# A change to a kernel

A Trainium2 kernel in raw Bass. Each change is traced through the code before it is run; then its result is given, and at the end why.

## The inputs

From the reference program:

~~~python
D_MODEL = 1024
BATCH = 1
SEQ = 256
DEPTH = 2
MEM_LEN = 256
EPS = 1e-6
N_EVEN = (DEPTH + 1) // 2
N_ODD = DEPTH // 2
MLSTM_HEADS = 4
MLSTM_DQK = 64
MLSTM_DV = 128
MLSTM_CHUNK = 64
GATE_SOFTCAP = 15.0
SB_HEADS = 4
SB_DH = 128
SB_BLOCK = 128
GDN_HEADS = 8
GDN_DK = 128
GDN_DV = 128
GDN_CONV = 4
GDN_CHUNK = 64
XA_HEADS = 4
XA_DH = D_MODEL // XA_HEADS
D_FF = 4 * D_MODEL
ML_QK = MLSTM_HEADS * MLSTM_DQK
ML_V = MLSTM_HEADS * MLSTM_DV
SB_W = SB_HEADS * SB_DH
AB_SIZES = (ML_QK, ML_QK, ML_V, ML_V, MLSTM_HEADS, MLSTM_HEADS, SB_W, SB_W, SB_W)
AB_IN = sum(AB_SIZES)
AB_OUT = ML_V + SB_W
GDN_QK = GDN_HEADS * GDN_DK
GDN_VW = GDN_HEADS * GDN_DV
GDN_CONV_CH = 2 * GDN_QK + GDN_VW
C_SIZES = (GDN_CONV_CH, GDN_VW, GDN_HEADS, GDN_HEADS)
C_IN = sum(C_SIZES)
HEAD_DIM = 64
ROPE_DIM = HEAD_DIM // 4
ROPE_THETA = 500000.0
N_FOX_HEADS = 8
N_DSA_HEADS = 8
N_MOBA_HEADS = D_MODEL // HEAD_DIM
DSA_KV_RANK = 128
DSA_NOPE_DIM = HEAD_DIM - ROPE_DIM
DSA_V_DIM = HEAD_DIM
def setup_inputs(seed=0):
    out = dict(first_inputs(seed))
    for name, value in second_inputs(seed + 1).items():
        if name != "x":
            out[name + "_2"] = value
    return out
def setup_inputs(seed=0):
    import zlib
    import numpy as np
    out = dict(_drawn_inputs(seed))
    spreads = {}
    factors = {'ab_b_i': 8.0,
     'ab_head_gain': 5.139,
     'c_head_gain': 6.787,
     'xa_norm': 8.0,
     'mem_norm': 8.0,
     'attn_norm_2': 5.035,
     'ffn_norm_2': 4.976,
     'final_norm_2': 2.839,
     'g_ckv_2': 8.0,
     'conv_b_2': 8.0}
    for name, (base, spread) in spreads.items():
        noise = np.random.default_rng([zlib.crc32(name.encode()), seed]).standard_normal(out[name].shape)
        drawn = base * np.exp(spread * noise) if base else spread * noise
        out[name] = jnp.asarray(drawn.astype(out[name].dtype))
    for name, factor in factors.items():
        out[name] = (out[name] * factor).astype(out[name].dtype)
    return out
~~~

## The kernel

This version passes the check below. Parts that the changes do not touch are left out, as marked.

~~~python
from contextlib import ExitStack
import numpy as np
import concourse.bass as bass
from concourse import mybir
F32 = mybir.dt.float32
F32R = mybir.dt.float32r
I32 = mybir.dt.int32
ACT = mybir.ActivationFunctionType
ALU = mybir.AluOpType
AX = mybir.AxisListType.X
P = 128
T = 256
TT = T // P
D = 1024
C = D // P
EPS = 1e-6
BIG = 1e30
TURN = (6.28125, 0.0019350051879882812, 3.0199159819656787e-07)
PI_IN = 3.1415925
PANEL = 8
RING = 6
LEAD = 3
BANKS = 4
ML_H, SB_H, GD_H, XA_H, FOX_H, DSA_H, IDX_H, MOBA_H = 4, 4, 8, 4, 8, 8, 4, 16
FF = 4096
FF2 = 2816
FF2_C = FF2 // P
TOPK = 64
LEVELS = 7
def stream_plan():
    plan = []
    def add(name, k, m):
        plan.append((name, k * m // (P * P * PANEL)))
    add("ab_in", D, 3 * D); add("xk0", D, D); add("ab_out", D, D)
    for l in range(2):
# ... lines 36 to 45 left out
N_PANELS = sum(n for _, n in stream_plan())
FIRST = {}
for _name, _n in stream_plan():
    FIRST[_name] = FIRST.get("end", 0)
    FIRST["end"] = FIRST[_name] + _n
CONSTS = {}
def _const_columns():
    at = 0
    for name, n in (("inv_freq", 1), ("eps", 1), ("zero", 1), ("ones", T), ("ident", P),
                    ("tri", P), ("rot", P), ("causal", TT * T),
                    ("causal_t", TT * T), ("strict_t", TT * T), ("strict01_t", TT * T), ("levels_t", LEVELS * P),
                    ("sel", 8 * P)):
        CONSTS[name] = (at, n)
        at += n
    return at
N_CONST = _const_columns()
SMALLS = {}
def _small_columns():
    at = 0
    for name, n in (("mix_norm", 2 * C), ("xa_norm", 2 * C), ("mem_norm", C), ("mlp_norm", 2 * C), ("final_norm", C),
                    ("attn_norm_2", 2 * C), ("ffn_norm_2", 2 * C), ("final_norm_2", C), ("ab_head_gain", ML_H),
                    ("c_head_gain", 1), ("c_conv_w", 24 * 4), ("conv_w_2", 2 * FF2_C * 3), ("conv_b_2", 2 * FF2_C),
                    ("g_ckv_2", 1), ("ab_b_i", 1), ("ab_b_f", 1), ("c_a_log", 1), ("c_dt_bias", 1), ("b_fox_f_2", 1),
                    ("w_if", C * 8), ("w_ba", C * 16), ("w_fi", C * 12), ("w_uk_2", DSA_H * 64), ("w_uv_2", DSA_H * 64)):
        SMALLS[name] = (at, n)
        at += n
    return at
N_SMALL = _small_columns()
class Counts:
    def __init__(self, eng, sems):
        self.eng, self.sems, self.seen = eng, sems, {}
    def expect(self, name, n=1):
        self.seen[name] = self.seen.get(name, 0) + n
        return self.seen[name]
    def more(self, name, n=1):
        self.eng.wait_ge(self.sems(name), self.expect(name, n))
def build_program(nc, panels, consts_in, smalls_in, x_in, mem_in, pos_in, out):
    with ExitStack() as ctx:
        def sb(name, shape, dt=F32):
            return ctx.enter_context(nc.sbuf_tensor(name, shape, dt))
        sems = {}
        def sem(name):
            if name not in sems:
                sems[name] = ctx.enter_context(nc.semaphore(name))
            return sems[name]
        def sb_over(name, over, shape, dt, over_dt):
            with nc.sbuf_tensor(over, shape, over_dt) as other:
                pass
            return sb(name, shape, dt), other
        ring_hi = sb("ring_hi", [P, RING, PANEL * P], F32R)
        ring, ring_lo = sb_over("ring", "ring_lo", [P, RING, PANEL * P], F32, F32R)
        consts = sb("consts", [P, N_CONST])
        smalls = sb("smalls", [P, N_SMALL])
# ... lines 99 to 105 left out
        WORK = 17208
# ... lines 107 to 111 left out
        ps_act = ctx.enter_context(nc.psum_tensor("ps_act", [P, BANKS, 2 * T], F32))
        ps_dve = ctx.enter_context(nc.psum_tensor("ps_dve", [P, BANKS, 2 * T], F32))
        panel_here = [sem(f"panel_here{i}") for i in range(RING)]
        def const(name, rows=P):
            at, n = CONSTS[name]
            return consts[0:rows, at:at + n]
        def small(name, rows=P):
            at, n = SMALLS[name]
            return smalls[0:rows, at:at + n]
# ... lines 121 to 123 left out
        def area(at, *shape, of=None):
            n = int(np.prod(shape))
            assert at + n <= WORK, (at, shape)
            v = (of or work)[:, at:at + n]
            if len(shape) == 2:
                return v.rearrange("p (a b) -> p a b", b=shape[1])
            if len(shape) == 3:
                return v.rearrange("p (a b c) -> p a b c", b=shape[1], c=shape[2])
            return v
        def pair(ap):
            return ap.rearrange("p (a b) -> p a b", b=T)
        def spread_rows(ap):
            return ap.rearrange("p (a b) -> p a b", a=1).broadcast_to((ap.shape[0], 2, ap.shape[1]))
        def plain(ap):
            return ap.bitcast(F32)
        SM = WORK - 8 * 512 - 48
# ... lines 140 to 158 left out
        HALF = GD_H // 2
# ... lines 160 to 172 left out
        EV_IQ, EV_IK, EV_KR, EV_CKV, EV_DQ, EV_FQ, EV_FK = 0, 2, 3, 4, 5, 9, 13
# ... lines 174 to 187 left out
        AT = WORK - 3 * 1024 - 2 * 768 - 2 * T - 48
# ... lines 189 to 201 left out
        angle = area(0, 4, T)
        block = ctx.enter_context(nc.Block())
        @block.sync
        def _(sp):
            first = CONSTS["ident"][0]
# ... lines 207 to 209 left out
            sp.dma_start(smalls[:, :], smalls_in).then_inc(sem("smalls_here"), 16)
            for s in range(RING):
                if s == 3:
                    sp.dma_start(consts[:, first:], consts_in[:, first:]).then_inc(sem("consts_here"), 16)
                sp.dma_start(ring[:, s, :], panels[s]).then_inc(panel_here[s], 16)
            sp.dma_start(memn[:, :, :], mem_in).then_inc(sem("memory_here"), 16)
            rounds = N_PANELS // RING
            with sp.Fori(1, rounds) as r:
                for s in range(RING):
                    sp.wait_ge(sem("panels_used"), r * RING + (s + 1 - RING))
                    sp.dma_start(ring[:, s, :], panels[r * RING + s]).then_inc(panel_here[s], 16)
            for n in range(rounds * RING, N_PANELS):
                sp.wait_ge(sem("panels_used"), n + 1 - RING)
                sp.dma_start(ring[:, n % RING, :], panels[n]).then_inc(panel_here[n % RING], 16)
            sp.wait_ge(sem("renewed"), 2 * C)
            sp.dma_start(out, xT[:, :, :]).then_inc(sem("stored"), 16)
            sp.wait_ge(sem("stored"), 16)
        @block.gpsimd
        def _(pool):
            def low_part(s, n):
                pool.wait_ge(sem("hi_made"), n + 1)
                pool.tensor_tensor(ring_lo[:, s, :], ring[:, s, :], plain(ring_hi[:, s, :]),
                                   ALU.subtract).then_inc(sem("lo_made"), 1)
            rounds = N_PANELS // RING
            with pool.Fori(0, rounds) as r:
                for s in range(RING):
                    low_part(s, r * RING + s)
            for n in range(rounds * RING, N_PANELS):
                low_part(n % RING, n)
        hidden_from = {}
        @block.tensor
        def _(pe):
            told = Counts(pe, sem)
            state = {"head": 0, "block": 0, "used": 0, "act": 0, "dve": 0}
            owner = {"act": [], "dve": []}
            def bank(who, freed_by):
                n = state[who]
                state[who] += 1
                if n >= BANKS:
                    name, value = owner[who][n - BANKS]
                    pe.wait_ge(sem(name), value)
                owner[who].append((freed_by, told.expect(freed_by)))
                return (ps_act if who == "act" else ps_dve)[:, n % BANKS, :]
            def mm(o, lhsT, rhs, start, stop, full=None):
                ins = pe.matmul(o, lhsT, rhs, start=start, stop=stop, skip_group_check=True)
                mark(ins, full)
            def mark(ins, full):
                if full:
                    ins.then_inc(sem(f"{full}_full"), 1)
                elif state["used"]:
                    ins.then_inc(sem("panels_used"), 1)
                    state["used"] -= 1
            def flip(o, a, full=None):
                mark(pe.transpose(o, a, ident[0:a.shape[0], 0:a.shape[0]]), full)
            def weights():
                n, b = divmod(state["block"], PANEL)
                if b == 0:
                    pe.wait_ge(sem("lo_made"), n + 1)
                state["block"] += 1
                return n % RING, slice(b * P, (b + 1) * P), b == PANEL - 1
            def product(o, w, x, start, stop, full, used=0):
                mm(o, w[0], x[0], start, False)
                mm(o, w[0], x[1], False, False)
                state["used"] += used
                mm(o, w[1], x[0], False, stop, full)
            def project(who, freed_by, src, k_chunks, m_tiles, need=None, skip=(), then=None, after=None):
                for m0 in range(0, m_tiles, 2):
                    o = bank(who, freed_by)
                    for m in range(m0, m0 + 2):
                        for k in range(k_chunks):
                            if need and m == 0:
                                need(k)
                            s, cols, ends = weights()
                            if m in skip:
                                state["used"] += ends
                                continue
                            last = k == k_chunks - 1 and (m == m0 + 1 or m + 1 in skip)
                            product(o[:, (m - m0) * T:(m - m0 + 1) * T], (ring_hi[:, s, cols], ring_lo[:, s, cols]),
                                    (src[0][:, k, :], src[1][:, k, :]), k == 0, k == k_chunks - 1,
                                    who if last else None, ends)
                    if then and m0 == 0:
                        then()
                    if after:
                        after(m0 // 2)
            def project_tokens(who, freed_by, src, n_banks):
                for p in range(n_banks):
                    o = bank(who, freed_by)
                    n = state["block"] // PANEL
                    pe.wait_ge(sem("lo_made"), n + 2)
                    state["block"] += 2 * PANEL
                    s = n % RING
                    hi, lo = (r[:, s:s + 2, :].rearrange("p m (k c) -> p m k c", c=P) for r in (ring_hi, ring_lo))
                    for t in range(TT):
                        for k in range(C):
                            end = t == TT - 1 and k == C - 1
                            ts = slice(t * P, (t + 1) * P)
                            a, b = src[0][:, k, ts], src[1][:, k, ts]
                            product(o[:, t * T:(t + 1) * T], (a, b), (hi[:, :, k, :], lo[:, :, k, :]), k == 0,
                                    k == C - 1, who if end else None, 2 if end else 0)
            def narrow(o, w, src, lo, hi, who=None):
                for k in range(C):
                    mm(o, w[:, k, lo:hi], src[:, k, :], k == 0, k == C - 1, who if k == C - 1 else None)
            def norm_sums(added=0):
                o = bank("act", "rstd")
                chunks = ([0, 1] if added else []) + list(range(2 * added, C))
                for k in chunks:
                    if k == 0 and added:
                        told.more("squares_added")
                    elif k % 2 == 0:
                        told.more("squared")
                    mm(o[:, 0:T], ones, sq[:, k, :], k == 0, k == chunks[-1], "act" if k == chunks[-1] else None)
            def pairs_of(name):
                def need(k):
                    if k % 2 == 0:
                        told.more(name)
                return need
            x_parts, mix_parts = (x_hi, x_lo), (mix_hi, mix_lo)
            def softmax_heads(heads, scores, values):
                at = {}
                for s in range(heads + 3):
                    if s < heads:
                        scores(s, bank("dve", "smax"))
                    if 2 <= s < heads + 2:
                        h = s - 2
                        o = bank("act", "act_out")
                        at[h] = told.seen["act_out"]
                        told.more("pnorm")
                        blocks = [(k, t, k * T + t * P) for k in range(2) for t in range(2)]
                        for n, (k, t, to) in enumerate(blocks):
                            flip(o[:, to:to + P], probs_sb[h % 3][:, t, k * P:(k + 1) * P],
                                 "act" if n == len(blocks) - 1 else None)
                    if s >= 3:
                        h = s - 3
                        pe.wait_ge(sem("act_out"), at[h])
                        o = bank("act", "mix_out")
                        parts = values(h)
                        p = probs_t[h % 2]
                        for n, (to, v) in enumerate(parts):
                            last = "act" if n == len(parts) - 1 else None
                            mm(o[:, to:to + T], v(0), p[:, 0:T], True, False)
                            mm(o[:, to:to + T], v(1), p[:, T:2 * T], False, True, last)
            def out_project():
                project("dve", "resid", mix_parts, C, 8, need=pairs_of("mix_parts"))
            def attend(name, pairs, keys, values, bias=None):
                at = {}
                feats = told.seen.get("mix_lo", 0)
                for s in range(pairs + 4):
                    if s < pairs:
# ... lines 358 to 361 left out
                        for t in range(TT):
                            n = (t + 1) * P
                            for i in range(2):
                                q, k = keys(s, slice(64 * i, 64 * i + 64))
                                mm(o[i][:, t * T:t * T + n], q[:, t * P:(t + 1) * P], k[:, 0:n], not bias, True,
                                   "dve" if t else None)
                    if 2 <= s < pairs + 2:
# ... lines 369 to 375 left out
                    if 3 <= s < pairs + 3:
# ... lines 377 to 379 left out
                        for i in range(2):
# ... lines 381 to 383 left out
                            a = o[:, (2 + i) * 65:(2 + i) * 65 + 65]
                            mm(a, pt[:, P:T], v[0], True, False)
                            mm(a, pt[:, T:T + P], v[1], False, True, "dve" if i else None)
                    if s >= 4:
                        p = s - 4
                        pe.wait_ge(sem("head_scaled"), told.seen["head_scaled"] - min(1, pairs + 3 - s))
                        head_cols[name, p] = state["act"] % BANKS
                        o = bank("act", "mix_lo")
# ... lines 392 to 394 left out
            def out_project_chunks(feats):
                project("dve", "resid", mix_parts, C, 8, need=lambda k: pe.wait_ge(sem("mix_lo"), feats + k + 1))
            def memory_keys(after=None):
                project("act", "mem_keys", x_parts, C, 8, need=pairs_of("mem_parts"), after=after)
            def xa():
                project_tokens("act", "mem_values", x_parts, 2)
                norm_sums(added=4)
                project_tokens("act", "mem_values", x_parts, 2)
                project("act", "act_out", x_parts, C, 8, need=pairs_of("normed"))
                pe.wait_ge(sem("act_out"), told.seen["act_out"])
                def scores(h, o):
                    for t in range(TT):
                        for c in range(2):
                            mm(o[:, t * T:(t + 1) * T], xq[:, 2 * h + c, t * P:(t + 1) * P], xk[:, 2 * h + c, :],
                               c == 0, c == 1, "dve" if t and c else None)
                def values(h):
                    return [(c * T, lambda k, c=c: xv[:, k, h * T + c * P:h * T + (c + 1) * P])
                            for c in range(2)]
                softmax_heads(XA_H, scores, values)
                out_project()
            def mlp(l):
                hidden_from[f"w1_{l}"] = state["dve"] % BANKS
                project("dve", "hidden", x_parts, C, FF // P, need=pairs_of("stream_parts"),
                        then=lambda: norm_sums(added=4))
                at = told.seen["hidden"] - FF // P // 2
                project("dve", "resid", (h_hi, h_lo), FF // P, C,
                        need=lambda k: pe.wait_ge(sem("hidden"), at + k // 2 + 1) if k % 2 == 0 else None)
            def ffn(l):
                hidden_from[f"up{l}"] = state["dve"] % BANKS
                project("dve", "ff_hidden", x_parts, C, 2 * FF2_C, need=pairs_of("stream_parts"),
                        then=lambda: norm_sums(added=4))
                at = told.seen["ff_hidden"] - FF2_C
                project("dve", "resid", (f_hi, f_lo), FF2_C, C,
                        need=lambda k: pe.wait_ge(sem("ff_hidden"), at + k + 1))
            def rotate(raw, at, made="act_out"):
                pe.wait_ge(sem(made), at)
                mm(bank("dve", "roped"), rot, raw, True, True, "dve")
            pe.wait_ge(sem("smalls_here"), 48)
            norm_sums()
            def gates_ab():
                o = bank("dve", "gate_sums")
                w_if = small("w_if").rearrange("p (k c) -> p k c", k=C)
                narrow(o[0:ML_H, 0:T], w_if, sq, 0, 4)
                narrow(o[0:ML_H, T:2 * T], w_if, sq, 4, 8, who="dve")
            project("act", "act_out", x_parts, C, 8, need=pairs_of("normed"), then=gates_ab)
            project_tokens("act", "act_out", x_parts, 2)
            def ml_rows(h):
                mm(bank("dve", "ml_d"), sel[0:ML_H, h, :], ab_rows[0:ML_H, 1:3, :], True, True, "dve")
            def ml_scores(h):
                o = bank("dve", "ml_p")
                r = slice(64 * (h % 2), 64 * (h % 2) + 64)
                for j in range(2):
                    mm(o[:, j * T:(j + 1) * T], ml_k[r, h // 2, j * P:(j + 1) * P], ml_q[r, h // 2, :],
                       True, True, "dve" if j else None)
            def ml_out(h):
                pe.wait_ge(sem("ml_p"), h + 1)
                o = bank("dve", "ml_h")
                for j in range(2):
                    mm(o[:, 0:T], ml_v[:, j, h * P:(h + 1) * P], ml_p[h % 2][:, j, :], j == 0, j == 1)
                for j in range(2):
                    mm(o[:, T:2 * T], ones, ml_p[h % 2][:, j, :], j == 0, j == 1, "dve" if j else None)
            def sb_scores(h):
                o = bank("act", "sb_z")
                for j in range(2):
                    mm(o[:, j * T:(j + 1) * T], sb_k[:, h, j * P:(j + 1) * P], sb_q[:, h, :], True, True,
                       "act" if j else None)
            def sb_sums(h):
                told.more("sb_s")
                o = bank("dve", "sb_arg")
                mm(o[:, 0:T], tri, sb_s[h % 2][:, 0, :], True, False)
                mm(o[:, 0:T], ones, sb_s[h % 2][:, 1, :], False, True)
                mm(o[:, T:2 * T], tri, sb_s[h % 2][:, 1, :], True, True, "dve")
            def sb_out(h):
                told.more("sb_w")
                o = bank("act", "mix_out")
                for j in range(2):
                    mm(o[:, 0:T], sb_v[:, j, h * P:(h + 1) * P], sb_z[h % 2][:, j, :], j == 0, j == 1,
                       "act" if j else None)
            def mlstm_products(s):
                if s in (2, 3):
                    project_tokens("act", "act_out", x_parts, 1)
                else:
                    project("act", "act_out", x_parts, C, 2)
# ... lines 478 to 493 left out
            told.more("gate_rows")
            o = bank("dve", "cols")
            for t in range(TT):
                flip(o[:, 4 * t:4 * t + 4], ab_rows[0:ML_H, 0, t * P:(t + 1) * P], "dve" if t == 1 else None)
# ... lines 498 to 505 left out
            def mlstm_norms(i):
                for g in range(2 if i == 1 else 0):
                    told.more("squared")
                    mm(bank("act", "rstd"), ones, sq[:, 2 * g:2 * g + 2, :], True, True, "act")
            memory_keys(mlstm_norms)
            project("dve", "resid", mix_parts, C, 8,
                    need=lambda k: told.more("mix_parts", 3 if k == 0 else 1) if k in (0, 2) else None)
            xa()
            mlp(0)
            norm_sums(added=3)
            def gates_c():
                o = bank("dve", "gate_sums")
                w_ba = small("w_ba").rearrange("p (k c) -> p k c", k=C)
                narrow(o[0:GD_H, 0:T], w_ba, sq, 0, 8)
                narrow(o[0:GD_H, T:2 * T], w_ba, sq, 8, 16, who="dve")
            def head_norm():
                told.more("squared")
                mm(bank("act", "rstd"), ones, qk_sq[state["head"] % 2], True, True, "act")
                state["head"] += 1
            project("dve", "conv", x_parts, C, 24, need=pairs_of("normed"), then=gates_c,
                    after=lambda i: head_norm() if i >= 7 else None)
            def with_gates(i):
                if i < 3:
                    head_norm()
                if i == 2:
                    told.more("gate_rows")
                    o = bank("dve", "cols")
                    for n in range(4):
                        flip(o[:, 8 * n:8 * n + 8], gd_row(n // 2)[:, (n % 2) * P:(n % 2 + 1) * P],
                             "dve" if n == 3 else None)
            project("act", "gate", x_parts, C, 8, after=with_gates)
            told.more("qk", GD_H)
            for half in range(2):
                for s in range(HALF + 1):
                    if s < HALF:
                        h = half * HALF + s
                        mm(bank("dve", "gb"), sel[0:GD_H, h, :], mixT[0:GD_H, 4:6, :], True, True, "dve")
                    if s:
                        h = half * HALF + s - 1
                        o = bank("dve", "attn")
                        for c in range(2):
                            cs = slice(c * P, (c + 1) * P)
                            mm(o[:, c * T:(c + 1) * T], qkv4[:, 1, h, cs], qkv4[:, 0:2, h, cs], True, True,
                               "dve" if c else None)
# ... lines 550 to 552 left out
                        for a in range(2):
                            for c in range(2):
                                flip(o[:, (2 * a + c) * P:(2 * a + c + 1) * P], qkv4[:, 1 + a, h, c * P:(c + 1) * P],
                                     "act" if a and c else None)
                t_at = {}
                for k in range(LEVELS):
# ... lines 559 to 597 left out
                for hh in range(HALF):
                    pe.wait_ge(sem("act_out"), at[hh])
                    o = bank("act", "act_out")
                    mm(o[:, 0:P], gd_tt[:, 2 * hh + 1, :], gd_vb[:, 2 * hh + 1, :], True, False)
                    mm(o[:, 0:P], gd_y[:, 2 * hh + 1, :], gd_b[:, 2 * hh, :], False, True, "act")
                    at[hh] = told.seen["act_out"]
                for hh in range(HALF):
                    h = half * HALF + hh
                    pe.wait_ge(sem("act_out"), at[hh])
                    o = bank("act", "osq")
                    mm(o[:, 0:P], gd_y[:, 2 * hh, :], gd_attn[:, 2 * hh, :], True, True)
                    mm(o[:, P:2 * P], gd_b[:, 2 * hh + 1, :], gd_attn[:, 2 * hh + 1, :], True, False)
                    mm(o[:, P:2 * P], gd_b[:, 2 * hh, :], qkv4[:, 0, h, P:2 * P], False, True, "act")
                for g in range(2):
                    pe.wait_ge(sem("osq"), told.seen["osq"] - 2 + 2 * g)
                    mm(bank("act", "rstd"), ones, sq[:, 4 + 2 * g:6 + 2 * g, :], True, True, "act")
                if half:
                    memory_keys()
            out_project()
# ... lines 617 to 620 left out
            def gates_even():
                o = bank("dve", "gate_sums")
                w_fi = small("w_fi").rearrange("p (k c) -> p k c", k=C)
                narrow(o[0:FOX_H, 0:T], w_fi, sq, 0, 8)
                for t in range(TT):
                    for k in range(C):
                        mm(o[:, T + 4 * t:T + 4 * t + 4], sq[:, k, t * P:(t + 1) * P], w_fi[:, k, 8:12], k == 0,
                           k == C - 1, "dve" if t and k == C - 1 else None)
            project("act", "act_out", x_parts, C, 4, need=pairs_of("normed"), then=gates_even)
            rope_from = told.seen["act_out"]
            project("act", "act_out", x_parts, C, 2, skip=(1,))
            ckv_at = told.seen["act_out"]
            told.more("tables")
# ... lines 634 to 640 left out
            for t in range(TT):
                for i in range(2):
                    o = bank("act", "idx_relu")
                    r = slice(64 * i, 64 * i + 64)
                    for g in range(2):
                        mm(o[:, g * T:(g + 1) * T], ev[r, EV_IQ + g, t * P:(t + 1) * P], ev[r, EV_IK, :], True,
# ... lines 647 to 662 left out
            def fox_bias(h, o):
                mm(o, sel_r[:, h * P:(h + 1) * P], spread_rows(rows_r), True, False)
            told.more("values_ones", 2)
            told.more("sel_ready")
# ... lines 667 to 675 left out
            ffn(0)
            project("dve", "moba_qk", x_parts, C, 16, need=pairs_of("stream_parts"),
                    then=lambda: norm_sums(added=4))
            for n in range(8):
# ... lines 680 to 689 left out
            norm_sums(added=3)
        @block.scalar
        def _(act):
            told = Counts(act, sem)
            state = {"n": 0, "norm": 0, "split": 0}
            said, last = {}, []
            def tell(ins, name):
                said[name] = said.get(name, 0) + 1
                ins.then_inc(sem(name), 1)
                last[:] = [name]
            def settle():
                if last:
                    act.wait_ge(sem(last[0]), said[last[0]])
            def step(ins):
                tell(ins, "act_step")
                settle()
            def reach(stage, i=0):
                while state["split"] <= min(FIRST[stage] + i + LEAD, N_PANELS - 1):
                    n = state["split"]
                    state["split"] += 1
                    act.wait_ge(panel_here[n % RING], 16 * (n // RING + 1))
                    tell(act.activation(ring_hi[:, n % RING, :], ring[:, n % RING, :], ACT.Copy), "hi_made")
            def take():
                n = state["n"]
                state["n"] += 1
                settle()
                act.wait_ge(sem("act_full"), n + 1)
                return ps_act[:, n % BANKS, :]
            def copy_out(dst, scale=1.0, name="act_out", cols=2 * T, func=ACT.Copy):
                src = take()[:, 0:cols]
                if len(dst.shape) == 3:
                    src = src.rearrange("p (a b) -> p a b", b=dst.shape[2])
                tell(act.activation(dst, src, func, scale=scale), name)
            def squares(stage, k, added=0):
                for c in range(0, C, 2):
                    reach(stage, -(-(c + 2) * k // PANEL) - 1)
                    told.more("resid")
                    tell(act.activation(sq[:, c:c + 2, :], xT[:, c:c + 2, :], ACT.Square),
                         "to_add" if c < 2 * added else "squared")
            def log_exp():
                act.preload_act_table_set("natural_log_exp_and_others")
            def rsqrt(cols, mean):
                log_exp()
                o = take()
                r = rstd[:, state["norm"] % 2, 0:cols]
                state["norm"] += 1
                m = meansq[:, (state["norm"] - 1) % 2, 0:cols]
                step(act.activation(m, o[:, 0:cols], ACT.Identity, bias=eps, scale=mean))
                step(act.activation(r, m, ACT.Ln))
                tell(act.activation(r, r, ACT.Exp, scale=-0.5), "rstd")
            def softmax_heads(heads, drain):
                for s in range(heads + 3):
                    if s < heads:
                        told.more("smax")
                        for t in range(2):
                            ins = act.activation(probs_sb[s % 3][:, t, :], scores_sb[s % 3][:, t, :], ACT.Exp,
                                                 bias=negmax[s % 3][:, t:t + 1], accum_out=rowsum[s % 3][:, t:t + 1])
                        tell(ins, "sexp")
                    if 2 <= s < heads + 2:
                        copy_out(probs_t[(s - 2) % 2], cols=2 * T)
                    if s >= 3:
                        drain(s - 3)
            def attend(pairs, chunk):
                for s in range(pairs + 4):
                    if s < pairs:
                        told.more("pair_max")
                        b = pair_scores[s % 3]
                        for n in range(4):
                            cols = P if n % 2 == 0 else T
                            ins = act.activation(b[:, n, 0:cols], b[:, n, 0:cols], ACT.Exp,
                                                 bias=pair_max[s % 3][:, 4 + n:5 + n])
                        tell(ins, "pair_exp")
                    if 2 <= s < pairs + 2:
                        for i in range(2):
                            copy_out(pair_pt[(s - 2) % 2][:, i, :], cols=T + P)
                    if s >= 4:
                        tell(act.activation(mix_hi[:, chunk + s - 4, :], take()[:, 0:T], ACT.Copy), "mix_hi")
            def values_out(dst):
                tell(act.activation(dst, take().rearrange("p (t h d) -> p t h d", t=2, d=64), ACT.Copy), "act_out")
            def logs(dst, src):
                log_exp()
                step(act.activation(dst, src, ACT.Abs))
                step(act.activation(dst, dst, ACT.Exp, scale=-1.0))
                return act.activation(dst, dst, ACT.Ln, bias=1.0)
            def memory_keys(l, start, stop):
                for p in range(start, stop):
                    reach(f"xk{l}", 2 * p + 1)
                    copy_out(xk[:, 2 * p:2 * p + 2, :], name="mem_keys")
            def xa(l):
                for p in range(4):
                    reach(f"xv{l}", 2 * p + 1)
                    if p == 2:
                        rsqrt(T, 1.0 / D)
                    copy_out(xv[:, :, p * T:(p + 1) * T], name="mem_values")
                for p in range(4):
                    reach(f"xq{l}", 2 * p + 1)
                    copy_out(xq[:, 2 * p:2 * p + 2, :], scale=(D // XA_H) ** -0.5)
                reach(f"xo{l}")
                softmax_heads(XA_H, lambda h: copy_out(mixT[:, 2 * h:2 * h + 2, :], name="mix_out"))
                squares(f"xo{l}", C, 4)
            def hidden_bank():
                n = state["hidden"]
                state["hidden"] += 1
                return ps_dve[:, n % BANKS, :]
            def mlp(l):
                state["hidden"] = hidden_from[f"w1_{l}"]
                reach(f"w1_{l}", 1)
                rsqrt(T, 1.0 / D)
                for m in range(0, FF // P, 2):
                    reach(f"w1_{l}", m + 1)
                    o = hidden_bank()
                    told.more("relu")
                    settle()
                    step(act.activation(o, o, ACT.Square))
                    tell(act.activation(h_hi[:, m:m + 2, :], pair(o), ACT.Copy), "hidden_hi")
                squares(f"w2_{l}", FF // P, 3)
            def ffn(l):
                state["hidden"] = hidden_from[f"up{l}"]
                reach(f"up{l}", 1)
                rsqrt(T, 1.0 / D)
                for m in range(FF2_C):
                    reach(f"up{l}", 2 * m + 1)
                    u = hidden_bank()[:, T:2 * T]
                    told.more("taps")
                    tell(act.activation(ff_s[m % 4], ff_y[m % 4], ACT.Silu), "ff_silu")
                    told.more("ff_gated")
                    tell(act.activation(f_hi[:, m, :], u, ACT.Copy), "ff_hi")
                squares(f"down{l}", FF2_C, 3 if l else 4)
# ... lines 818 to 846 left out
            for s in range(SB_H + 2):
                reach("ab_in", min(13 + 2 * s, 23))
                if s == 1:
                    rsqrt(T, 1.0 / D)
                if s >= 2:
                    copy_out(mixT[:, ML_H + s - 2, :], cols=T, name="mix_out")
                if s < SB_H:
                    o = pair(take())
# ... lines 855 to 895 left out
            def silu(p):
                told.more("conv")
                tell(act.activation(qkv[:, 2 * p:2 * p + 2, :], conv_y[p % 4], ACT.Silu), "silu")
            def head_squares(h):
                settle()
                tell(act.activation(qk_sq[h % 2], qkv4[:, 0:2, h, :], ACT.Square), "squared")
# ... lines 902 to 1036 left out
        def _(dve):
# ... lines 1038 to 1040 left out
            def tell(ins, name):
                said[name] = said.get(name, 0) + 1
                ins.then_inc(sem(name), 1)
                last[:] = [name]
            def settle():
                if last:
                    dve.wait_ge(sem(last[0]), said[last[0]])
            def step(ins):
                tell(ins, "dve_step")
                settle()
            def take():
                n = state["n"]
                state["n"] += 1
                settle()
                dve.wait_ge(sem("dve_full"), n + 1)
                return ps_dve[:, n % BANKS, :]
            def factors(cols):
                told.more("rstd")
                state["norm"] += 1
                n = (state["norm"] - 1) % 2
                f, m = rstd[:, n, 0:cols], meansq[:, n, 0:cols]
                step(dve.tensor_tensor(m, m, f, ALU.mult))
                step(dve.scalar_tensor_tensor(m, m, -0.5, f, ALU.mult, ALU.mult))
                step(dve.scalar_tensor_tensor(f, m, 1.5, f, ALU.add, ALU.mult))
                return f
            def spread(ap, n):
                return ap.rearrange("p (a b) -> p a b", a=1).broadcast_to((ap.shape[0], n, ap.shape[1]))
            def renorm(x, gain, name):
                f = factors(T)
                for c in range(C):
                    tell(dve.scalar_tensor_tensor(x[:, c, :], x[:, c, :], gain[:, c:c + 1], f, ALU.mult, ALU.mult),
                         name)
            def in_parts(hi, lo, x, cs, name):
                settle()
                step(dve.tensor_copy(hi[:, cs, :], x[:, cs, :]))
                tell(dve.tensor_tensor(lo[:, cs, :], x[:, cs, :], plain(hi[:, cs, :]), ALU.subtract), name)
            def norm(gain, x_free=None):
                f = factors(T)
                def whole(c0):
                    for c in range(c0, c0 + 2):
                        ins = dve.scalar_tensor_tensor(sq[:, c, :], xT[:, c, :], gain[:, c:c + 1], f, ALU.mult,
                                                       ALU.mult)
                    tell(ins, "dve_step")
# ... lines 1084 to 1092 left out
                def add_squares(c):
                    told.more("to_add")
                    if c:
                        settle()
                        tell(dve.tensor_tensor(sq[:, 0:2, :], sq[:, 0:2, :], sq[:, c:c + 2, :], ALU.add),
                             "squares_added" if c == 2 * add - 2 else "dve_step")
# ... lines 1099 to 1115 left out
            def mix_parts(drained):
                for c in range(0, C, 2):
                    if drained[c // 2]:
                        told.more("mix_out", drained[c // 2])
                    in_parts(mix_hi, mix_lo, mixT, slice(c, c + 2), "mix_parts")
            def mix_half(p0):
                for c in (2 * p0, 2 * p0 + 2):
                    in_parts(mix_hi, mix_lo, mixT, slice(c, c + 2), "mix_parts")
            def mem_parts():
                for c in range(0, C, 2):
                    in_parts(x_hi, x_lo, memn, slice(c, c + 2), "mem_parts")
# ... lines 1127 to 1172 left out
            def rope(raw):
                o = pair(take())
                dve.tensor_tensor(rope_tmp, o, spread(sinT[:, :], 2), ALU.mult)
                step(dve.tensor_tensor(raw, raw, spread(cosT[:, :], 2), ALU.mult))
                tell(dve.tensor_tensor(raw, raw, rope_tmp, ALU.add), "roped")
            def causal_mask(name):
                return pair(const(name))
            xa_gain, mlp_gain, ffn_gain = small("xa_norm"), small("mlp_norm"), small("ffn_norm_2")
            zero = const("zero")
            def xa(l):
                norm(xa_gain[:, l * C:(l + 1) * C], ("mem_values", 4))
                softmax_heads(XA_H, pair(zero.broadcast_to((P, TT * T))))
                mix_parts([1, 1, 1, 1])
                residual(mlp_gain[:, l * C:(l + 1) * C], add=4)
            def mlp(l):
                f = spread(factors(T), 2)
                assert state["n"] % BANKS == hidden_from[f"w1_{l}"]
                for m in range(0, FF // P, 2):
                    o = pair(take())
                    tell(dve.scalar_tensor_tensor(o, o, 0.0, f, ALU.max, ALU.mult), "relu")
                    cs = slice(m, m + 2)
                    told.more("hidden_hi")
                    tell(dve.tensor_tensor(h_lo[:, cs, :], o, plain(h_hi[:, cs, :]), ALU.subtract), "hidden")
                residual(add=3)
# ... lines 1197 to 1216 left out
            def log_sigmoid(x, logs):
                return dve.scalar_tensor_tensor(logs, x, 0.0, logs, ALU.min, ALU.subtract)
# ... lines 1219 to 1265 left out
            tell(dve.tensor_copy(ab_cols[:, 0:8], take()[:, 0:8]), "cols")
            causal_t = causal_mask("causal_t")
            def ml_rows(h):
                o = take()
                dve.scalar_tensor_tensor(ml_d[h % 2], spread(o[:, 0:T], 2), -1.0, causal_t, ALU.mult, ALU.add)
                tell(dve.tensor_copy(ml_e[h % 3], o[:, T:2 * T]), "ml_d")
# ... lines 1272 to 1335 left out
            def head_scale(h):
                f = factors(2 * T)
                dve.scalar_tensor_tensor(qkv4[:, 0, h, :], qkv4[:, 0, h, :], P ** -0.5, f[:, 0:T],
                                         ALU.mult, ALU.mult)
                tell(dve.tensor_tensor(qkv4[:, 1, h, :], qkv4[:, 1, h, :], f[:, T:2 * T], ALU.mult), "qk")
# ... lines 1341 to 1347 left out
            tell(dve.tensor_scalar(gd_cols[:, 4:6, :], gd_cols[:, 0:2, :], -1.0, None, ALU.mult), "cols")
# ... lines 1349 to 1351 left out
            levels = const("levels_t").rearrange("p (k c) -> p k c", c=P)
            def mix_heads(half):
                for g in range(2):
                    f = factors(2 * T)
                    h = half * HALF + 2 * g
                    v = qkv4[:, 2, h:h + 2, :]
                    step(dve.scalar_tensor_tensor(v, v, small("c_head_gain"), pair(f), ALU.mult, ALU.mult))
                    tell(dve.tensor_tensor(mixT[:, h:h + 2, :], v, gate[:, h:h + 2, :], ALU.mult), "mixed")
            for half in range(2):
                for s in range(HALF + 1):
# ... lines 1362 to 1367 left out
                    if s:
# ... lines 1369 to 1376 left out
                        tell(dve.tensor_tensor(gd_attn[:, js, :], o[:, :, 0, :], gd_dec[h % 2], ALU.mult), "attn")
                dve.wait_ge(sem("attn"), half * HALF + HALF)
                def cut(k, g):
                    settle()
                    tell(dve.tensor_tensor(gd_b[:, 4 * g:4 * g + 4, :], gd_at[:, 4 * g:4 * g + 4, :],
                                      spread(levels[:, k, :], 4), ALU.mult), "b_ready")
                def renew(m, g):
                    o = take().rearrange("p (j b) -> p j b", b=P)
                    m = m[:, 4 * g:4 * g + 4, :]
                    tell(dve.tensor_tensor(m, m, o, ALU.subtract), "t_ready")
                for g in range(2):
                    cut(0, g)
                for g in range(2):
                    dve.wait_ge(sem("b_ready"), half * 2 * LEVELS + g + 1)
                    o = take().rearrange("p (j b) -> p j b", b=P)
                    gs = slice(4 * g, 4 * g + 4)
# ... lines 1393 to 1478 left out
def blocks_of(w):
    k, m = w.shape
    return w.reshape(k // P, P, m // P, P).transpose(2, 0, 1, 3).reshape(-1, P, P)
def columns(a):
    a = np.asarray(a)
    return a.reshape(-1, P).T
def feature_major(a):
    return np.ascontiguousarray(a.T.reshape(C, P, T).transpose(1, 0, 2))
# ... lines 1487 to 1515 left out
    def put(name, a):
        at, n = SMALLS[name]
        a = a.reshape(a.shape[0], -1)
        assert a.shape[1] == n, (name, a.shape)
        s[0:a.shape[0], at:at + n] = a
# ... lines 1521 to 1539 left out
    def put(name, a):
        at, n = CONSTS[name]
        c[0:a.shape[0], at:at + n] = a.reshape(a.shape[0], n)
# ... lines 1543 to 1575 left out
def kernel(**inputs):
# ... lines 1577 to 1585 left out
    args = [nc.dram_tensor(n, a.shape, mybir.dt.from_np(a.dtype), kind="ExternalInput").ap()
            for n, a in arrays.items()]
    out = nc.dram_tensor("out_t", (P, C, T), F32, kind="ExternalOutput").ap()
# ... lines 1589 to 1593 left out
~~~

## The check

Each version is built for the chip and then run in the instruction-level simulator with its race detector on. The run must end, and the outputs must be finite and agree with the reference within bounds. A version can fail by a data race, a semaphore race, a deadlock, NaN or inf, wrong values, a read of memory that it has not written, or a refusal by the build. The simulator fills memory that was never written with NaN and refuses most reads of bytes that still belong to an earlier tile. The race detector takes semaphore waits and drains, with what follows from them, as order. Queue order serves between TensorE's matmuls and transposes, except in the row-tile case below; on another engine it does not order a compute instruction's write after an earlier compute instruction's read, whatever the distance. It also counts as data races, when nothing orders them, two engines on one PSUM bank and 32-partition quadrant, reads included; two matmuls from different row tiles of one tiling mode into one bank and quadrant; and two Pool instructions in which different Q7 cores both read or both write the same 16 partitions, the cores being counted from each operand's start partition. A wait on an engine's compute instruction covers its earlier compute instructions. Most reads of SBUF or PSUM bytes last written under another tensor's name are refused, padding included.

## Change 1, to the kernel above

~~~diff
--- before.py
+++ after.py
@@ -261,32 +261,44 @@
                     state["used"] -= 1
             def flip(o, a, full=None):
                 mark(pe.transpose(o, a, ident[0:a.shape[0], 0:a.shape[0]]), full)
-            def weights():
-                n, b = divmod(state["block"], PANEL)
-                if b == 0:
+            def low_ready(n, b):
+                if b % (PANEL // 1) == 0:
                     pe.wait_ge(sem("lo_made"), n + 1)
-                state["block"] += 1
-                return n % RING, slice(b * P, (b + 1) * P), b == PANEL - 1
-            def product(o, w, x, start, stop, full, used=0):
-                mm(o, w[0], x[0], start, False)
-                mm(o, w[0], x[1], False, False)
-                state["used"] += used
-                mm(o, w[1], x[0], False, stop, full)
             def project(who, freed_by, src, k_chunks, m_tiles, need=None, skip=(), then=None, after=None):
                 for m0 in range(0, m_tiles, 2):
                     o = bank(who, freed_by)
                     for m in range(m0, m0 + 2):
-                        for k in range(k_chunks):
-                            if need and m == 0:
-                                need(k)
-                            s, cols, ends = weights()
+                        half, k = o[:, (m - m0) * T:(m - m0 + 1) * T], 0
+                        while k < k_chunks:
+                            n, b0 = divmod(state["block"], PANEL)
+                            s, blocks = n % RING, min(PANEL - b0, k_chunks - k)
+                            state["block"] += blocks
                             if m in skip:
-                                state["used"] += ends
+                                pe.wait_ge(sem("lo_made"), n + 1)
+                                state["used"] += 1
+                                k += blocks
                                 continue
-                            last = k == k_chunks - 1 and (m == m0 + 1 or m + 1 in skip)
-                            product(o[:, (m - m0) * T:(m - m0 + 1) * T], (ring_hi[:, s, cols], ring_lo[:, s, cols]),
-                                    (src[0][:, k, :], src[1][:, k, :]), k == 0, k == k_chunks - 1,
-                                    who if last else None, ends)
+                            arriving = need and m == 0
+                            if b0 == 0 and not arriving:
+                                pe.wait_ge(sem("hi_made"), n + 1)
+                            for i in range(2):
+                                for b in range(b0, b0 + blocks):
+                                    kk, cols = k + b - b0, slice(b * P, (b + 1) * P)
+                                    last = kk == k_chunks - 1
+                                    if i == 0:
+                                        if arriving:
+                                            need(kk)
+                                            low_ready(n, b)
+                                        mm(half, ring_hi[:, s, cols], src[0][:, kk, :], kk == 0, False)
+                                        mm(half, ring_hi[:, s, cols], src[1][:, kk, :], False, False)
+                                    if i == 1 and not arriving:
+                                        low_ready(n, b)
+                                    if i == (0 if arriving else 1):
+                                        state["used"] += b == PANEL - 1
+                                        full = last and (m == m0 + 1 or m + 1 in skip)
+                                        mm(half, ring_lo[:, s, cols], src[0][:, kk, :], False, last,
+                                           who if full else None)
+                            k += blocks
                     if then and m0 == 0:
                         then()
                     if after:
@@ -295,17 +307,22 @@
                 for p in range(n_banks):
                     o = bank(who, freed_by)
                     n = state["block"] // PANEL
-                    pe.wait_ge(sem("lo_made"), n + 2)
                     state["block"] += 2 * PANEL
                     s = n % RING
                     hi, lo = (r[:, s:s + 2, :].rearrange("p m (k c) -> p m k c", c=P) for r in (ring_hi, ring_lo))
+                    pe.wait_ge(sem("hi_made"), n + 2)
                     for t in range(TT):
+                        half = o[:, t * T:(t + 1) * T]
+                        ts = slice(t * P, (t + 1) * P)
+                        for k in range(C):
+                            mm(half, src[0][:, k, ts], hi[:, :, k, :], k == 0, False)
+                            mm(half, src[1][:, k, ts], hi[:, :, k, :], False, False)
+                        if t == 0:
+                            pe.wait_ge(sem("lo_made"), n + 2)
                         for k in range(C):
                             end = t == TT - 1 and k == C - 1
-                            ts = slice(t * P, (t + 1) * P)
-                            a, b = src[0][:, k, ts], src[1][:, k, ts]
-                            product(o[:, t * T:(t + 1) * T], (a, b), (hi[:, :, k, :], lo[:, :, k, :]), k == 0,
-                                    k == C - 1, who if end else None, 2 if end else 0)
+                            state["used"] += 2 if end else 0
+                            mm(half, src[0][:, k, ts], lo[:, :, k, :], False, k == C - 1, who if end else None)
             def narrow(o, w, src, lo, hi, who=None):
                 for k in range(C):
                     mm(o, w[:, k, lo:hi], src[:, k, :], k == 0, k == C - 1, who if k == C - 1 else None)
~~~

### Trace

1. The diff, hunk by hunk.
   - `weights()` and `product()` are removed, and `low_ready(n, b)` waits on `lo_made`.
   - `project` walks panel segments. For each segment it issues the `ring_hi` products, then the `ring_lo` products. When `arriving`, all three products stay together per block. It touches `ring_hi`, `ring_lo`, the bank half, `hi_made`, `lo_made`, `state["used"]` and `state["block"]`.
   - The skip branch waits on `lo_made` once and adds one to `used`.
   - `project_tokens` waits on `hi_made` at n+2, issues 16 hi products, waits on `lo_made` at n+2 (t = 0 only), then issues 8 low products per token half.

2. Segment arithmetic for k_chunks = 8, m_tiles = 8. The block count starts at a multiple of 8, so `n, b0 = divmod(...)` gives b0 = 0 and `min(8 - 0, 8 - 0)` = 8. The block count grows by 8 and `k += blocks` ends the loop after one segment. For k_chunks = 32 there are four segments of 8.
   For FF2_C = 22, m = 0 starts at b0 = 0 and gives segments 8, 8, 6. m = 1 starts at b0 = 6 and gives 2, 8, 8, 4. m = 2 starts at b0 = 4 and gives 4, 8, 8, 2. m = 3 starts at b0 = 2 and gives 6, 8, 8, ending on a panel boundary. Eight tiles use 176 blocks, 22 panels. `kk = k + b - b0` runs 0..21 once per tile, as before.

3. Is a panel ever read without its wait? In the non-arriving case with b0 = 0, `pe.wait_ge(sem("hi_made"), n + 1)` precedes the hi reads, and `low_ready(n, 0)` precedes the first low read. `b % (PANEL // 1) == 0` is true only for b = 0.
   For the segment at b0 = 6 (m = 1 of the down projection) neither wait fires. The panel's blocks 0..5 were consumed by m = 0, arriving, where `low_ready(n, 0)` waited on `lo_made` n+1. For b0 = 4 at m = 2, m = 1's last segment had b0 = 0 and passed both waits before it ended. Every partial segment therefore follows a b0 = 0 segment of the same panel on the same queue. A wait on `lo_made` n+1 also covers the hi part, because pool issues the subtract only after `pool.wait_ge(sem("hi_made"), n + 1)`.

4. Does the `hi_made` wait prove that the right panel was split? `reach` tells `hi_made` once per panel in order, and only the scalar engine increments it. Value n+1 therefore means panels 0..n are split. With pool and TensorE both waiting on it and nobody clearing it, there is no ambiguous wait. `lo_made` is likewise incremented by pool alone.

5. Was an ordering carried by the earlier `lo_made` wait lost? The old wait implied the pool's subtract, and through it the scalar engine's stream up to that `hi_made`. The printed pool block holds nothing but `low_part`, so the only pool product is `ring_lo`. The new `hi_made` n+1 wait gives the same scalar prefix directly. `ring_lo` is waited for separately before its reads. Nothing else was carried.

6. Can a slot be refilled too soon? SP waits `panels_used >= n + 1 - RING` before the DMA into `ring[:, n % RING, :]`, the bytes of `ring_lo`. For n = 6 it needs 1. Panel 0's count is added by `state["used"] += b == PANEL - 1`, evaluated only in the low pass (i == 1) or with the low product when arriving. The increment goes on that low matmul, or on the next non-full one when it carries `full`.
   The hi reads of all eight blocks are issued before the low product of the last block (b == PANEL - 1), so they precede the increment. The Trainium skill (TensorE page) states that matmuls start and complete in program order, so the increment covers them.
   Pool's own reads of `ring` and `ring_hi` must be finished too. TensorE waits on `lo_made` n+1 before any low product of panel n, so the increment follows it. The scalar engine rewrites `ring_hi` only after `panel_here`, which follows the same chain.

7. Skip branch: `skip=(1,)`, m_tiles 2, C = 8. For m = 1, b0 = 0 and blocks = 8. The wait `lo_made` n+1 is made, and `used` rises by 1, the same total as the old `ends` sum. The wait keeps pool's subtract ahead of the refill. For m = 0, kk = 7, `last` is true and `m + 1 in skip` is true, so `full` marks it and `act_full` gets its one increment. Both pending counts (m = 0's deferred one and the skipped panel's) then go on the next two non-full matmuls, as before.

8. Count of `panels_used` in `project_tokens`: `used += 2` only at t = 1, k = 7, whose matmul carries `who`. The two counts go to the next two unmarked matmuls. During t = 0 `end` is false, so nothing is added early. The hi reads of t = 1 precede the count. For t = 1 no new wait is needed, since `lo_made` n+2 was already reached at t = 0.

9. Could the new waits form a cycle? For tokens with n, the first wait is `hi_made` n+2, and the old one was `lo_made` n+2, which needed that same hi value plus pool. The new one is met no later. At most two counts are pending there from an earlier `full`. The old code stood at a stronger wait with the same pending counts. After the hi wait, the first hi matmuls flush them without needing pool. The later `lo_made` n+2 needs only pool, whose instructions wait for `hi_made` n+2, already reached. In `project` the same holds with n+1, and `bank()` is called at the same point as before.

10. PSUM accumulation. In `project`, `kk == 0` starts on the hi, src[0] matmul. The low product for kk = 0 uses start False later and accumulates onto set bits. Does the second half's start harm the first? The Trainium skill's PSUM page says a first matmul clears bits over the whole bank and the quadrants written, but not data. Half m0 receives its last low product before m0 + 1 issues anything, because the `while` loop finishes first. In `project_tokens` all 24 matmuls of t = 0 precede t = 1's start. Neither sum is reopened.
    The stop flag falls on the low product with kk = k_chunks - 1, or k = C - 1, the last issued in its group.

11. Are the terms unchanged? Old `project`: Whi·xhi, Whi·xlo, Wlo·xhi. New: the same three with the same lhsT and rhs. Old tokens: a·hi, a·lo, b·hi. New: src0·hi, src1·hi, src0·lo. The sets match; only the fp32 summation order moves. Operand shapes and dtypes are unchanged, so no new legality question arises.

12. Source arrival. `arriving` is `need and m == 0`, and `need(kk)` is called once per kk ascending, before both products that read `src[..][:, kk, :]`. In the down projection `need` waits `ff_hidden` at at+kk+1 each time. `told.more` counts advance as before. For m = 1 all source chunks were awaited at m = 0. Overwrites of the sources hang on events after the `full` matmul, still the last of each bank, so the moved reads lie before it.

13. Remaining names: `weights` and `product` have no printed caller left. Several TensorE lines are left out (for example 478 to 493 and 680 to 689), so a hidden caller cannot be ruled out from print. The printed stages go through `project` and `project_tokens`. The local `half` inside `project` and `project_tokens` does not disturb the outer `for half in range(2)`.

14. Weighing: no fault was met. The riskiest new access is the read of `ring_hi` before pool has finished with the panel, together with the later slot refill. It is closed by `pe.wait_ge(sem("hi_made"), n + 1)` before the reads, and by the `used` count being raised only on low products behind `low_ready`. The partial segments for 22 chunks close by the b0 = 0 waits of the preceding tile. The forecast is that the version passes; the small remaining doubt lies in the omitted lines.

Verdict before the run: it passes the check (chance of passing: 95 in 100).

### Result

The version passed the check. It also gave the right result on a Trainium2 chip.

## Why change 1 passed

A near version failed with a data race:

~~~text
RaceCondition: Single-core race (core 0)
WRITE(ring) without proper synchronization with prior op WRITE(ring_lo) which is Pool instruction #319, but this WRITE is only synchronized with Pool instructions through #318. The current op is SDMA packets on HWDGE queue of SP (qSPDynamicHW) engines 0,1,2,3,4,5,6,7,8,9,10,11,12,13,14,15 (#281 on engine 0).
Prior Instruction I-168 :  PL TensorTensor wait:S[hi_made]>=R[Pool_tmp_165] out=[dt.float32r@ring_lo_set+5120:[[6144, 128], [1, 1024]]] in=[dt.float32@ring_set+5120:[[6144, 128], [1, 1024]], dt.float32@ring_hi_set+5120:[[6144, 128], [1, 1024]]] op=AluOpType.subtract  update:S[lo_made]++1
[cut]
~~~

From that version to this one:

~~~diff
--- before.py
+++ after.py
@@ -275,4 +275,5 @@
                             state["block"] += blocks
                             if m in skip:
+                                pe.wait_ge(sem("lo_made"), n + 1)
                                 state["used"] += 1
                                 k += blocks
~~~

Each refill of a ring slot overwrites `ring_lo`, because `ring` is laid over it. SP starts the refill on `panels_used` alone, so every increment must follow Pool's subtract for that panel. For multiplied panels the count rises only with a low product, behind `low_ready` or the `lo_made` wait at n + 2.

The skipped panel of `skip=(1,)` is the weak place. It has no product, yet `state["used"] += 1` releases it, and a later non-full matmul carries the increment. Only `pe.wait_ge(sem("lo_made"), n + 1)` in that branch puts Pool's subtract first. The kernel before the change had this wait inside `weights()`, which was called before the skip test.

The near version lacks just that line. Its message names the SP DMA's WRITE(ring) against Pool #319's WRITE(ring_lo) at `ring_lo_set+5120`, which is slot 5 (5 × 1024). The DMA is ordered only through Pool #318, one subtract short. That #319 is the skipped panel's subtract is likely: the message names no panel, but the one differing line acts only there.

The ordering need comes from the code's overlay and waits; the message confirms it.

The trace in hindsight. The forecast was right. Step 7 decided it: "The wait keeps pool's subtract ahead of the refill" is exactly what the near version's run shows.

Step 14 is false where it says the count is "raised only on low products behind `low_ready`". The skip branch also raises it, with no product, behind its own `lo_made` wait, and `project_tokens` uses an n + 2 wait instead of `low_ready`. Its choice of the early `ring_hi` read as riskiest also misses the skipped panel, although it names the slot refill.

Step 12's claim about source overwrites and step 13's about callers rest partly on left-out lines. The pass settles both doubts for the simulator, and the correct chip result agrees. Step 12 also miscounts: when `arriving`, `need(kk)` precedes three products that read the source chunk, not two, which does not change its conclusion.

To carry over. When a change moves or splits the wait that guards a streamed buffer, list every place that counts a slot as used, including branches that skip the data, and check that each still follows the last other engine's access to that slot.
